# A change to a kernel

A Trainium2 kernel in Tile. Each change is traced through the code before it is run; then its result is given, and at the end why.

## The inputs

From the reference program:

~~~python
D_MODEL = 1024
BATCH = 1
SEQ = 512
DEPTH = 2
CHUNK = 64
N_META = 16
Q_BLOCK = 128
N_A = max(1, DEPTH // 2)
N_B = DEPTH - N_A
N_HEADS = 8
A_HEAD_DIM = D_MODEL // N_HEADS
A_KV_HEADS = 2
IDX_HEADS = 8
IDX_DIM = 64
TOPK_MAX = 256
A_Q = N_HEADS * A_HEAD_DIM
A_KV = A_KV_HEADS * A_HEAD_DIM
A_IDXQ = IDX_HEADS * IDX_DIM
A_SPLITS = [A_Q, A_Q + A_KV, A_Q + 2 * A_KV, A_Q + 2 * A_KV + A_IDXQ,
            A_Q + 2 * A_KV + A_IDXQ + IDX_DIM]
A_IN = A_Q + 2 * A_KV + A_IDXQ + IDX_DIM + IDX_HEADS
B_HEAD_DIM = D_MODEL // (2 * N_HEADS)
B_V_DIM = 2 * B_HEAD_DIM
B_Q = 2 * N_HEADS * B_HEAD_DIM
B_KV = 2 * N_HEADS * B_HEAD_DIM + N_HEADS * B_V_DIM
REL_BUCKETS = 32
REL_MAX_DIST = 128
D_FF = 2816
CONV_W = 3
EPS = 1e-6
NEG_INF = -1e30
FAR_CHUNK = 1 << 30
kernel_name = "yoco_dsa_diffattn_convffn_trunk"
_drawn_inputs = setup_inputs
def setup_inputs(seed: int = 0) -> dict:
    key = jax.random.key(seed)
    ks = jax.random.split(key, 26)
    f32 = jnp.float32
    def nrm(k, shape, scale):
        return jax.random.normal(k, shape, f32) * scale
    def gain(k, shape):
        return 1.0 + 0.05 * jax.random.normal(k, shape, f32)
    return {
        "x": nrm(ks[0], (BATCH, SEQ, D_MODEL), 1.0),
        "meta_tokens": nrm(ks[1], (N_META, D_MODEL), 1.0),
        "rel_table": nrm(ks[2], (REL_BUCKETS, N_HEADS), 0.5),
        "ln_attn_g": gain(ks[3], (DEPTH, D_MODEL)),
        "ln_ffn_g": gain(ks[4], (DEPTH, D_MODEL)),
        "w_in_a": nrm(ks[5], (N_A, D_MODEL, A_IN), D_MODEL ** -0.5),
        "w_o_a": nrm(ks[6], (N_A, A_Q, D_MODEL), A_Q ** -0.5),
        "qn_a": gain(ks[7], (N_A, A_HEAD_DIM)),
        "kn_a": gain(ks[8], (N_A, A_HEAD_DIM)),
        "kv_norm_g": gain(ks[9], (D_MODEL,)),
        "w_kv_b": nrm(ks[10], (D_MODEL, B_KV), D_MODEL ** -0.5),
        "kn_b": gain(ks[11], (B_HEAD_DIM,)),
        "w_q_b": nrm(ks[12], (N_B, D_MODEL, B_Q), D_MODEL ** -0.5),
        "qn_b": gain(ks[13], (N_B, B_HEAD_DIM)),
        "lam_q1": nrm(ks[14], (N_B, B_HEAD_DIM), 0.1),
        "lam_k1": nrm(ks[15], (N_B, B_HEAD_DIM), 0.1),
        "lam_q2": nrm(ks[16], (N_B, B_HEAD_DIM), 0.1),
        "lam_k2": nrm(ks[17], (N_B, B_HEAD_DIM), 0.1),
        "subln_b": gain(ks[18], (N_B, B_V_DIM)),
        "w_o_b": nrm(ks[19], (N_B, N_HEADS * B_V_DIM, D_MODEL), (N_HEADS * B_V_DIM) ** -0.5),
        "w_up": nrm(ks[20], (DEPTH, D_MODEL, 2 * D_FF), D_MODEL ** -0.5),
        "conv_w": nrm(ks[21], (DEPTH, CONV_W, 2 * D_FF), CONV_W ** -0.5),
        "conv_b": nrm(ks[22], (DEPTH, 2 * D_FF), 0.01),
        "w_down": nrm(ks[23], (DEPTH, D_FF, D_MODEL), D_FF ** -0.5),
    }
def setup_inputs(seed=0):
    import zlib
    import numpy as np
    out = dict(_drawn_inputs(seed))
    spreads = {}
    factors = {'qn_a': 4.619,
     'kn_a': 4.793,
     'lam_q1': 200.0,
     'conv_b': 4.514,
     'kn_b': 3.111,
     'qn_b': 3.179,
     'subln_b': 2.944}
    for name, (base, spread) in spreads.items():
        noise = np.random.default_rng([zlib.crc32(name.encode()), seed]).standard_normal(out[name].shape)
        drawn = base * np.exp(spread * noise) if base else spread * noise
        out[name] = __import__('jax').numpy.asarray(drawn.astype(out[name].dtype))
    for name, factor in factors.items():
        out[name] = (out[name] * factor).astype(out[name].dtype)
    return out
~~~

## The kernel

This version passes the check below. Parts that the changes do not touch are left out, as marked.

~~~python
import heapq
import math
import concourse.bass as bass
import concourse.tile as tile
from concourse import mybir
from concourse._compat import with_exitstack
from concourse.masks import make_identity
F32 = mybir.dt.float32
F32R = mybir.dt.float32r
AF = mybir.ActivationFunctionType
OP = mybir.AluOpType
PSUM = bass.MemoryType.PSUM
# ... lines 13 to 15 left out
T = 528
NM = 16
NB = 4
HN = (272, 256)
# ... lines 20 to 27 left out
C_G = 0
# ... lines 29 to 45 left out
    def tile(self, shape, dt, tag, name, bufs=None):
        return self.p.tile(shape, dt, tag=tag, name=name, bufs=self.b[tag])
class Weights:
    RAW = 3
    RING = {"w": 3, "s": 2}
    def __init__(self, nc, pool, par):
        self.nc, self.pool, self.par = nc, pool, par
        self.units, self.loads, self.raw, self.out = [], [], {}, {}
        self.loaded = self.scaled = self.ready = self.taken = self.freed = 0
        self.held = {"w": 0, "s": 0}
        self.sums, self.summed = {}, 0
        self.extra = None
    def add(self, src, n=8, m=128, g=None, lo="v", fold=None):
        self.units.append(("c", (len(self.loads),), n, m, lo))
        self.loads.append((src, n, m, g, fold))
    def add_pair(self, a, b):
        r = (len(self.loads), len(self.loads) + 1)
        for kind in ("G", "S12", "S34", "A22"):
            self.units.append((kind, r, 8, 128, "p" if kind == "A22" else "v"))
        for src in (a, b):
            self.loads.append((src, 8, 128, None, None))
    def load(self):
        src, n, m, g, fold = self.loads[self.loaded]
        raw = self.pool.tile([128, 8, 128], F32, tag="raw", name="raw", bufs=self.RAW)
        dst = raw[:, :n, :m]
        self.nc.sync.dma_start(dst if fold is None else dst.rearrange("p (a k) c -> p a k c", a=fold), src)
        self.raw[self.loaded] = raw
        self.loaded += 1
    def scale(self):
        src, n, m, g, fold = self.loads[self.scaled]
        if g is not None:
# ... lines 77 to 81 left out
    def add_up(self):
        kind, rs = self.units[self.summed][:2]
        if self.ring(kind) == "s":
            g, v = (self.raw[r] for r in rs)
            t = self.extra.tile([128, 8, 128], F32, tag="S", name="S", bufs=2)
            add = self.nc.gpsimd.tensor_tensor
            if kind == "S12":
                add(t[:, 0:4], v[:, 0:4], v[:, 4:8], op=OP.add)
                add(t[:, 4:8], t[:, 0:4], g[:, 0:4], op=OP.subtract)
                self.s2 = t[:, 4:8]
            else:
                add(t[:, 0:4], g[:, 0:4], v[:, 0:4], op=OP.subtract)
                add(t[:, 4:8], g[:, 4:8], self.s2, op=OP.subtract)
            self.sums[self.summed] = t
        self.summed += 1
    def can_add_up(self):
# ... lines 98 to 100 left out
        if self.ring(kind) == "s":
            return self.extra is not None and rs[-1] < self.scaled and len(self.sums) < 2
        return True
    def split(self):
        nc = self.nc
        kind, rs, n, m, lo = self.units[self.ready]
        ring = self.ring(kind)
        pool, tag = (self.pool, "") if ring == "w" else (self.extra, "s")
        if ring == "s":
            r = self.sums.pop(self.ready)
# ... lines 111 to 115 left out
        hi = pool.tile([128, 8, 128], F32R, tag=tag + "hi", name="hi", bufs=self.RING[ring])
        lt = pool.tile([128, 8, 128], F32R, tag=tag + "lo", name="lo", bufs=self.RING[ring])
        nc.scalar.copy(hi[:, :n, :m], r)
        eng = nc.vector if lo == "v" else nc.gpsimd
        eng.tensor_tensor(lt[:, :n, :m], r, hi[:, :n, :m].bitcast(F32), op=OP.subtract)
# ... lines 121 to 123 left out
        self.out[self.ready] = (hi, lt)
        self.held[ring] += 1
        self.ready += 1
    def can_split(self):
# ... lines 128 to 131 left out
        if ring == "s" and self.extra is None:
# ... lines 133 to 160 left out
class Trunk:
# ... lines 162 to 167 left out
    def pool(self, name, bufs=1, space=None):
        kw = {} if space is None else {"space": space}
        return self.tc.tile_pool(name=name, bufs=bufs, **kw)
    def pe(self, us):
        self.clock += us
        if self.bg is not None:
# ... lines 174 to 177 left out
    def poll(self):
        while self.later and self.later[0][0] <= self.clock:
            heapq.heappop(self.later)[2]()
        while self.bg is not None and self.credit > 0:
# ... lines 182 to 190 left out
    def fill(self, us):
        end = self.clock + us
        while self.filler is not None and self.clock < end:
            try:
                if next(self.filler) is False:
# ... lines 196 to 201 left out
    def drain(self):
        while self.filler is not None:
            c = self.clock
            self.fill(1e6)
            assert self.filler is None or self.clock > c, "filler is blocked"
    def run(self, gen):
        for _ in gen:
            self.poll()
    def mm(self, out, w, x, k, s, kw=0, kx=0, m=128, start=0, first=False, last=False):
        c0 = start if s == 0 else 0
# ... lines 212 to 215 left out
        for p, (wi, xi) in enumerate(((0, 0), (0, 1), (1, 0))):
# ... lines 217 to 219 left out
    def lin(self, x, evac, n=8, m=128, start=0, halves=(0, 1), w=None, kw=0, kx=0, done=True, tag="sp"):
        if w is None:
# ... lines 222 to 230 left out
    def halves(self, name):
        return tuple(self.ps.tile([128, 512], F32, tag="one", name=name) for _ in range(2))
# ... lines 233 to 237 left out
    def setup(self):
# ... lines 239 to 255 left out
        for s in (1, 0):
            c = slice(HO[s], HO[s] + HN[s])
# ... lines 258 to 283 left out
    def plan_weights(self):
        a, add = self.a, self.wt.add
        add(a["w_in"][16][:, :, 0:72], m=72)
        for j in range(4):
            add(a["w_in"][12 + j], lo="v" if j < 2 else "p")
        for j in range(8, 12):
            add(a["w_in"][j], lo="p")
        for j in range(8):
            add(a["w_in"][j], lo="p")
        wo = a["w_o_a"].rearrange("(a m) p k c -> a p m k c", m=2)
        for g in range(2):
            for j in range(4):
                add(wo[j][:, :, 4 * g:4 * g + 4, :], lo="p" if g == 0 else "v", fold=2)
        self.plan_ffn(0)
        for p in range(4):
            for src, j, g in self.project_order(p):
                add(a[src][j], g=C_G + 8 * g)
        for m in range(KC):
            add(a["w_o_b"][m][:, 0:6, :], n=6)
        wo = a["w_o_b"].rearrange("(a m) p k c -> a p m k c", m=4)
        for j in range(2):
            add(wo[j][:, :, 6:8, :], fold=4)
        self.plan_ffn(1)
    def project_order(self, p):
        return [("w_kv", p, 2), ("w_kv", 4 + p, 2), ("w_q", p, 3), ("w_q", 4 + p, 3),
                ("w_kv", 8 + 2 * p, 2), ("w_kv", 9 + 2 * p, 2)]
    PARTS = ((0, 6), (6, 12), (12, 17), (17, 22))
    PLAIN = 2
    def plan_ffn(self, l):
        wu, wd = self.a["w_up"][l], self.a["w_down"][l]
        for f in range(NF):
            if f < self.PLAIN:
                for e in range(2):
                    self.wt.add(wu[f + NF * e])
            else:
                self.wt.add_pair(wu[f], wu[f + NF])
            for f0, f1 in self.PARTS:
                if f == (f1 if f1 < NF else NF - 1):
                    for m in range(KC):
                        self.wt.add(wd[m][:, f0:f1, :], n=f1 - f0)
    def table(self, func, after=None):
        src = self.warm[:, 0:1] if after is None else after
        self.nc.scalar.activation(self.warm[:src.shape[0], 1:2], src, func, scale=0.0)
    def lam(self, tmp):
        nc, par = self.nc, self.par
        lam = tmp.tile([128, 4], F32, name="lam")
        junk = tmp.tile([128, 64], F32, name="junk")
        for s in range(2):
            c = C_LAM + 128 * s
            nc.vector.tensor_tensor_reduce(out=junk, in0=par[:, c:c + 64], in1=par[:, c + 64:c + 128],
                                           scale=1.0, scalar=0.0, op0=OP.mult, op1=OP.add,
                                           accum_out=lam[:, s:s + 1])
        nc.scalar.activation(lam[:, 0:2], lam[:, 0:2], AF.Exp)
        nc.vector.tensor_sub(lam[:, 2:3], lam[:, 1:2], lam[:, 0:1])
        nc.vector.tensor_scalar(self.nlam, lam[:, 2:3], 1.0, -LAM_INIT, op0=OP.mult, op1=OP.add)
    HALF_REL = ((0, 512), (512, NREL))
    def bias_table(self, ps, tmp):
        nc = self.nc
        b = ps.tile([128, 1024], F32, tag="sp", name="btab")
        for (c0, c1), oh in zip(self.HALF_REL, self.oh):
            row = tmp.tile([8, T], F32, tag="q", name="brow", bufs=16)
            n = c1 - c0
            nc.tensor.matmul(b[:8, c0:c0 + n], self.tab, oh[:, :n], start=True, stop=True)
            nc.vector.tensor_scalar(row[:, :n], b[:8, c0:c0 + n], -1.0, None, op0=OP.mult)
            nc.gpsimd.dma_start(self.nbias[:, :, c0:c1], row[:, None, :n].to_broadcast([8, 128, n]))
        self.pe(2.2)
        big = tmp.tile([64, 64], F32, name="big")
        nc.gpsimd.memset(big, BIG)
        nc.gpsimd.dma_start(
            bass.AP(tensor=self.nbias.tensor, offset=self.nbias.offset + 127 + 464,
                    ap=[[NREL - 1, 64], [128 * NREL, 8], [1, 64]]), big[:, None, :].to_broadcast([64, 8, 64]))
        nc.gpsimd.dma_start(
            self.mbias, bass.AP(tensor=self.nbias.tensor, offset=self.nbias.offset + 127 + 400,
                                ap=[[NREL - 1, 16], [128 * NREL, 8], [1, 16]]))
    def bias(self, pool, i, h, bufs):
        if i < 0:
            return self.mbias[:, h, :]
        k = n_keys(i)
        t = pool.tile([128, T], F32, tag="nb", name="nb", bufs=bufs)
        self.nc.sync.dma_start(
            t[:, :k], bass.AP(tensor=self.nbias.tensor,
                              offset=self.nbias.offset + h * 128 * NREL + 127 + 528 - k,
                              ap=[[NREL - 1, 128], [1, k]]))
        return t[:, :k]
    def xtile(self, s):
        n = HN[s] + 8 * s
        full = tuple(self.X.tile([128, 8, n], F32R, tag=f"x{w}{s}", name=f"x{w}{s}") for w in "hl")
        return tuple(t[:, :, 8 * s:] for t in full) + full
    def add_h(self, m, ps, s, start=0, whole=False):
        c0 = start if s == 0 else HO[1]
        c1 = T if s == 1 or whole else HN[0]
        self.nc.vector.tensor_tensor(self.h[m][:, c0:c1], ps[:, 240 + c0:240 + c1], self.h[m][:, c0:c1], op=OP.add)
    def norm_sum(self, tmp, s, m, start=0):
        nc = self.nc
        c0, n = (start, HN[s] - start) if s == 0 else (HO[s], HN[s])
        acc = self.acc[s][:, :n]
        if m == 0:
            nc.scalar.activation(acc, self.h[m][:, c0:c0 + n], AF.Square)
        else:
# ... lines 383 to 389 stand in the diff
        w = n // nt
        def stats():
            st = ps.tile([128, 512], F32, tag="one", name="st")
            for c in range(nt):
                nc.tensor.matmul(st[:w, 2 * c:2 * c + 2], self.acc[s][:, c * w:(c + 1) * w], self.ones,
                                 start=True, stop=True)
            r = tmp.tile([128, 16], F32, tag="nr", name="nr", bufs=2)
            nc.scalar.activation(r[:w, 0:2 * nt], st[:w, 0:2 * nt], AF.Sqrt, bias=self.eps[:w], scale=1.0 / D)
            nc.vector.reciprocal(r[:w, 8:8 + 2 * nt], r[:w, 0:2 * nt])
            self.pe(0.214 * nt)
            self.defer(0.5 * gap, lambda: apply(r))
        def apply(r):
            R = ps.tile([128, 512], F32, tag="one", name="R")
            for c in range(nt):
                nc.tensor.transpose(R[:, c * w:(c + 1) * w], r[:w, 8 + 2 * c:9 + 2 * c].to_broadcast([w, 128]),
                                    self.ident[:w, :w])
            self.pe(0.107 * nt)
            dst[s] = self.xtile(s)
            xh, xl = dst[s][:2]
            o = c0 - HO[s]
            for m in range(KC):
                xf = tmp.tile([128, T], F32, tag=self.xx[0], name="nxf", bufs=self.xx[1])
                hm = self.h[m][:, c0:c0 + n]
                if g is None:
                    nc.vector.tensor_tensor(xf[:, :n], hm, R[:, :n], op=OP.mult)
# ... lines 415 to 422 stand in the diff
        st = self.ps.tile([128, 512], F32, tag="one", name="stk")
        rhs = self.ones if groups == 1 else self.ind
        for c in range(6):
            self.nc.tensor.matmul(st[:88, 2 * c:2 * c + 2], sq[:, 88 * c:88 * (c + 1)], rhs, start=True, stop=True)
        self.pe(6 * 0.214)
        return st
    def query_stats(self, sq, rhs, blocks=range(-1, NB)):
        st = self.ps.tile([128, 512], F32, tag="one", name="stq")
        for b in blocks:
            c0, n = q_cols(b)
            c = 2 * b if b >= 0 else 8
            self.nc.tensor.matmul(st[:n, c:c + 2], sq[:, c0:c0 + n], rhs, start=True, stop=True)
        self.pe(len(blocks) * 0.214)
        return st
    def replicate(self, tmp, r, groups):
        nc = self.nc
        R = self.ps.tile([128, 1024], F32, tag="sp", name="Rk")
        if groups > 1:
            w = 128 // groups
            ex = tmp.tile([128, 6, 128], F32, tag="ex", name="ex")
            nc.gpsimd.tensor_scalar(ex[:88].rearrange("p c (g w) -> p c g w", g=groups),
                                    r[:88, :, :, None].to_broadcast([88, 6, groups, w]), 1.0, 1.0,
                                    op0=OP.mult, op1=OP.mult)
        for c in range(6):
            src = r[:88, c, 0:1].to_broadcast([88, 128]) if groups == 1 else ex[:88, c, :]
            nc.tensor.transpose(R[:, 248 + 88 * c:336 + 88 * c], src, self.ident[:88, :88])
        self.pe(6 * 0.107)
        return R[:, 248:776]
    def values(self, vp, vf, tag, dst, bufs=1):
        nc = self.nc
        vt = self.ps.tile([128, 1024], F32, tag="sp", name="vt")
        for c in range(5):
            k0, n = key_chunk(c)
            nc.tensor.transpose(vt[:n, c * 128:(c + 1) * 128], vf[:, k0:k0 + n], self.ident)
        self.pe(5 * 0.107)
        vh = vp.tile([128, 5, 128], F32R, tag=tag + "h", name="vh", bufs=bufs)
        vl = vp.tile([128, 5, 128], F32R, tag=tag + "l", name="vl", bufs=bufs)
        for n, c0, c1 in ((128, 0, 4), (16, 4, 5)):
            v = vt[:n, 128 * c0:128 * c1].rearrange("p (c d) -> p c d", d=128)
            nc.scalar.copy(vh[:n, c0:c1], v)
            nc.vector.tensor_tensor(vl[:n, c0:c1], v, vh[:n, c0:c1].bitcast(F32), op=OP.subtract)
        dst.append((vh, vl))
    def mixer_a(self):
        nc, par = self.nc, self.par
        self.xx, self.tm = ("xx", 8), ("tm", 3)
        with self.pool("ap") as ap:
            A = {"ap": ap, "ps": self.ps, "x": [None, None]}
            self.start_a(A)
            self.index_a(A)
            self.attend_a(A)
    def start_a(self, A):
        nc, ap, ps, x = self.nc, A["ap"], A["ps"], A["x"]
        wt = self.wt
        self.tab = ap.tile([32, 8], F32, name="tab")
        nc.scalar.dma_start(self.tab, self.a["table"])
        self.oh = []
        for c0, c1 in self.HALF_REL:
            self.oh.append(ap.tile([32, T], F32, tag="q", name="oh", bufs=16))
            nc.scalar.dma_start(self.oh[-1][:, :c1 - c0], self.a["onehot"][:, c0:c1])
        for s in (1, 0):
            c0, n = HO[s], HN[s]
            sq = []
            for j in range(4):
                t = ap.tile([128, 2, 272], F32, tag="q", name="nsq", bufs=16)
                nc.scalar.activation(t[:, :, :n], self.hall[:, 2 * j:2 * j + 2, c0:c0 + n], AF.Square)
                sq.append(t)
            for a, b in ((0, 1), (2, 3), (0, 2)):
                nc.vector.tensor_tensor(sq[a][:, :, :n], sq[a][:, :, :n], sq[b][:, :, :n], op=OP.add)
            nc.vector.tensor_tensor(self.acc[s], sq[0][:, 0, :n], sq[0][:, 1, :n], op=OP.add)
            self.norm(ap, s, x, C_G)
            if s == 1:
                self.flush()
                wt.pump()
        jobs = [(ps.tile([128, 1024], F32, tag="sp", name="lin"), wt.take(), m, c)
                for m, c in ((72, 0), (128, NM))]
        jobs.append((self.halves("linh"), wt.take(), 128, NM))
        self.run(self.lin_many(x, jobs, 1))
        self.flush()
        self.run(self.lin_many(x, jobs, 0))
        kp, qp, qp1 = (j[0] for j in jobs)
# ... lines 503 to 508 left out
        for b in (0, 64):
            nc.vector.tensor_tensor(klst[b:b + 64], kp[0:64, 240:768], kst[0:64].bitcast(F32), op=OP.subtract)
# ... lines 511 to 519 left out
        def evac(p):
            for e in range(2):
# ... lines 522 to 527 left out
                for u, o, n, c in parts:
                    src = u[a:a + 64, o:o + n]
                    nc.scalar.copy(t[a:a + 64, c:c + n], src)
                    nc.vector.tensor_tensor(t[b:b + 64, c:c + n], src, t[a:a + 64, c:c + n].bitcast(F32),
                                            op=OP.subtract)
                qi.append(t)
# ... lines 534 to 540 left out
    def index_a(self, A):
# ... lines 542 to 545 left out
        def kv():
            for j in range(2):
# ... lines 548 to 560 left out
                def apply(kg, r):
# ... lines 562 to 566 left out
                    nc.gpsimd.tensor_tensor(kl, kg, kh.bitcast(F32), op=OP.subtract)
                    A["k"].append((kh, kl))
# ... lines 569 to 578 left out
        for i in (3, 2, 1, 0):
            K = n_keys(i)
            W[i] = ap.tile([128, K], F32, name=f"W{i}")
            for h in range(8):
# ... lines 583 to 585 left out
                for k0, k1 in self.spans(K):
                    o = ps.tile([128, 512], F32, tag="one", name="is")[:, :k1 - k0]
# ... lines 588 to 634 left out
    def queries_a(self, A, g):
        nc, ap, ps = self.nc, A["ap"], A["ps"]
        rq = A["rq"][g] = ap.tile([128, 4, 40], F32, name=f"rq{g}")
        def evac(p, hh):
# ... lines 639 to 644 left out
            nc.vector.scalar_tensor_tensor(ql, src, self.gs[:, 0:1], qh.bitcast(F32), op0=OP.mult, op1=OP.subtract)
            A["q"].append((qh, ql))
            self.defer(1.5, lambda: stats(sq, hh))
        def stats(sq, hh):
# ... lines 649 to 651 left out
            if hh == 3:
                for n, c0, c1 in ((128, 0, 32), (16, 32, 40)):
                    v = rq[:n, :, c0:c1]
# ... lines 655 to 662 left out
    def attend_a(self, A):
# ... lines 664 to 681 left out
        def prep(j):
# ... lines 683 to 691 left out
            else:
                while A["M"][i] is None:
# ... lines 694 to 700 left out
        def score(j):
# ... lines 702 to 712 left out
            for k0, k1 in self.spans(K):
                s = ps.tile([128, 512], F32, tag="one", name="sa")[:nq, :k1 - k0]
                for p, (q, k) in enumerate(((qh, kh), (qh, kl), (ql, kh))):
# ... lines 716 to 733 left out
        def wo(g):
# ... lines 735 to 745 left out
            for a in range(3):
                if a:
                    w.append(self.wt.take())
# ... lines 749 to 755 left out
            w.append(self.wt.take())
# ... lines 757 to 763 left out
        self.after_h1 = lambda: self.norm(ap, 1, self.next_x, C_G + 8)
# ... lines 765 to 771 left out
            normalise(j - 1)
            self.fill(self.GAP_A)
        normalise(3)
        for u, (g, i) in enumerate(units):
            (c0, nq), K = q_cols(i), n_keys(i)
            chunks = [4] + list(range(i + 1))
            nch = len(chunks)
            vh, vl = A["v"][g]
            pv = None
            pend = None
            if u + 1 < len(units) and units[u + 1][0] == 1 and g == 0:
                self.drain()
                self.filler = wo(0)
            if g == 1 and u == 5:
                og[1] = [tuple(self.X.tile([128, 8, HN[s]], F32R, tag=f"x{w}{s}", name=f"x{w}{s}") for w in "hl")
                         for s in range(2)]
            for t in range(max(nch + 1, 5)):
                j = 4 * (u + 1) + t
                if t < 4:
                    prep(j + 1)
                    score(j)
                if 1 <= t <= 4:
                    normalise(j - 1)
                if pend is not None:
                    ci, c, nk, ph, pl = pend
                    if pv is None:
                        pv = ps.tile([128, 512], F32, tag="one", name="pv")
                    for p, (v, pp) in enumerate(((vh, ph), (vh, pl), (vl, ph))):
                        nc.tensor.matmul(pv[:, :4 * nq], v[:nk, c, :], pp[:nk, :, :nq],
                                         start=(ci == 0 and p == 0), stop=(ci == nch - 1 and p == 2))
                    self.pe(3 * mm_cost(4 * nq))
                    pend = None
                if t < nch:
                    c = chunks[t]
                    k0, nk = key_chunk(c)
                    pt = ps.tile([128, 4, 128], F32, tag="one", name="pt")
                    for hh in range(4):
                        nc.tensor.transpose(pt[:nk, hh, :nq], P[4 * u + hh][0][:nq, k0:k0 + nk],
                                            self.ident[:nq, :nq])
                    self.pe(4 * 0.107)
                    ph = ap.tile([128, 4, 128], F32R, tag="ph", name="ph", bufs=2)
                    pl = ap.tile([128, 4, 128], F32R, tag="pl", name="pl", bufs=2)
                    nc.scalar.copy(ph[:nk, :, :nq], pt[:nk, :, :nq])
                    nc.vector.tensor_tensor(pl[:nk, :, :nq], pt[:nk, :, :nq], ph[:nk, :, :nq].bitcast(F32),
                                            op=OP.subtract)
                    pend = (t, c, nk, ph, pl)
                elif t == nch:
                    s = int(i >= 2)
                    d0 = c0 - HO[s]
                    src = pv[:, :4 * nq].rearrange("p (h q) -> p h q", q=nq)
                    oh, ol = (z[:, 0:4, d0:d0 + nq] for z in og[g][s])
                    nc.scalar.copy(oh, src)
                    nc.vector.tensor_tensor(ol, src, oh.bitcast(F32), op=OP.subtract)
                    finished.add((g, i))
                    if u == len(units) - 1:
                        j0 = 4 * u + 3
                        self.table(AF.Sqrt, P[j0][1][:, 2:3])
                self.fill(self.GAP_A)
            if g == 1 and i == 2:
                self.filler = self.chain(self.filler, wo(1))
        self.drain()
        self.flush()
    GAP_A = 0.85
    @staticmethod
    def chain(*gens):
        for g in gens:
            if g is not None:
                yield from g
    def ffn(self, l):
        nc, par, ps = self.nc, self.par, self.ps
        st0 = 0 if l == 0 else 12
        t0 = 0 if l == 0 else NM
        n = T - t0
        wt, x = self.wt, self.next_x
        cb = C_CONV + l * 176
        cnt = [0]
        self.xx, self.tm = ("ah", 8), ("c1", 2)
        mid = (st0 + T) // 2
        N = T - mid
        with self.pool("fp") as fp:
# ... lines 852 to 876 stand in the diff
            def product(w, wk, xs, xk, c0):
                out = ps.tile([128, 512], F32, tag="one", name="pr")[:, :N]
                for k in range(4):
                    for p, (wi, xi) in enumerate(((0, 0), (0, 1), (1, 0))):
                        nc.tensor.matmul(out, w[wi][:, wk + k, :], xs[xi][:, xk + k, c0:c0 + N],
                                         start=(k == 0 and p == 0), stop=(k == 3 and p == 2))
                    self.pe(3 * mm_cost(N))
                    self.poll()
                return out
            def up_pair(f):
                def small(name):
                    return fp.tile([128, 264], F32, tag="p", name=name, bufs=8)[:, :N]
                def add(out, p, q, eng=nc.vector):
                    eng.tensor_tensor(out, p, q, op=OP.add)
                x0, x1 = x[0][2:], x[1][2:]
                ug, uv = (fp.tile([128, T], F32, tag=t, name=t, bufs=1 + (t == "uv")) for t in ("ug", "uv"))
                G = wt.take()
                P1 = product(G, 0, x0, 0, st0)
                p1 = small("p1")
                nc.scalar.copy(p1, P1)
                P2 = product(G, 4, x0, 4, st0)
                wt.done()
                add(ug[:, st0:mid], P2, p1)
                S12 = wt.take()
                P5 = product(S12, 0, TT[0], 0, 0)
                p5 = small("p5")
                nc.scalar.copy(p5, P5)
                P6 = product(S12, 4, TT[1], 0, 0)
                wt.done("s")
                u2 = small("u2")
                add(u2, P6, p1)
                u4 = small("u4")
                add(u4, u2, p5, nc.gpsimd)
                S34 = wt.take()
                P7 = product(S34, 0, TT[2], 0, 0)
                u3 = small("u3")
                add(u3, P7, u2)
                add(uv[:, mid:T], u3, p5, nc.gpsimd)
                P3 = product(S34, 4, x1, 4, mid - 264)
                wt.done("s")
                add(ug[:, mid:T], P3, u4)
                evac(ug, f, 0, 0)
                A22 = wt.take()
                P4 = product(A22, 0, TT[3], 0, 0)
                wt.done()
                add(uv[:, st0:mid], P4, u3)
                evac(uv, f, 1, 0)
            def evac(u, f, e, off=240):
                j = f + NF * e
                w0, w1, w2, b = (par[:, cb + 44 * q + j:cb + 44 * q + j + 1] for q in range(4))
                t = fp.tile([128, T], F32, tag=f"c{e}", name=f"c{e}", bufs=2)
                nc.scalar.activation(t[:, :n], u[:, off + t0:off + T], AF.Identity, bias=b, scale=w2)
                for d, w in ((1, w1), (2, w0)):
                    z = d if l == 0 else 0
                    nc.vector.scalar_tensor_tensor(t[:, z:n], u[:, off + t0 + z - d:off + T - d], w, t[:, z:n],
                                                   op0=OP.mult, op1=OP.add)
                conv[e] = t
                if e == 1:
                    c = conv[0]
                    nc.scalar.activation(c[:, :n], c[:, :n], AF.Silu)
                    nc.vector.tensor_tensor(c[:, :n], c[:, :n], t[:, :n], op=OP.mult)
                    ah = fp.tile([128, T], F32R, tag="ah", name="ah", bufs=8)
                    al = fp.tile([128, T], F32R, tag="al", name="al", bufs=8)
# ... lines 940 to 952 stand in the diff
                    nc.scalar.copy(u[:, st0:272], out[0][:, st0:272])
                    nc.scalar.copy(u[:, 272:T], out[1][:, 0:256])
                    evac(u, j // 2, j % 2, 0)
                else:
                    evac(out, j // 2, j % 2)
                wt.done()
            def part(t, c0, c1, o):
                return t[c0 == 272][:, 0:c1 - c0] if isinstance(t, tuple) else t[:, o:o + c1 - c0]
            def block(t, w, f, k, cols, first, last):
                for p, (wi, ai) in enumerate(((0, 0), (0, 1), (1, 0))):
                    for c0, c1, o in cols:
                        nc.tensor.matmul(part(t, c0, c1, o), w[wi][:, k, :], acts[f][ai][:, c0:c1],
                                         start=(first and p == 0), stop=(last and p == 2))
                for c0, c1, o in cols:
                    self.pe(3 * mm_cost(c1 - c0))
                self.poll()
            cols = ((272, 528, 512), (0, 272, 240)) if l == 0 else ((0, 512, 0),)
            def add(t, m, cols, squares):
                for c0, c1, o in cols:
                    hv = self.h[m][:, t0 + c0:t0 + c1]
                    nc.vector.tensor_tensor(hv, part(t, c0, c1, o), hv, op=OP.add)
                    if squares:
                        self.norm_sum(fp, int(c0 == 272), m)
            def down(f0, f1):
                last = f1 == NF
                squares = last and l == 0
                nf = f1 - f0
                def new():
                    cnt[0] += 1
                    if cnt[0] % 2:
                        t = ps.tile([128, 1024], F32, tag="sp", name="dn")
                    elif l == 1:
                        t = ps.tile([128, 512], F32, tag="one", name="dn")
                    else:
                        t = self.halves("dn")
                    return t, wt.take()
                groups = [(0, 1), (2,), (3,), (4,), (5,), (6, 7)] if last else [(m,) for m in range(KC)]
                for grp in groups:
                    tw = [new() for _ in grp]
                    passes = [[c] for c in cols] if squares and grp == (6, 7) else [cols]
                    if grp == (6, 7) and l == 1:
                        for (t, w), m in zip(tw, grp):
                            for k in range(nf):
                                block(t, w, f0 + k, k, cols, k == 0, k == nf - 1)
                            finish(t, m)
                        continue
                    for ci, cc in enumerate(passes):
                        for k in range(nf):
                            for t, w in tw:
                                block(t, w, f0 + k, k, cc, k == 0, k == nf - 1)
                        for (t, w), m in zip(tw, grp):
                            add(t, m, cc, squares)
                            if l == 1 and last:
                                nc.sync.dma_start(self.out[m * 128:(m + 1) * 128, :], self.h[m][:, NM:T])
                            if ci == len(passes) - 1:
                                wt.done()
                        if squares and grp == (6, 7) and ci == 0:
                            self.norm(fp, 1, self.next_x)
            def finish(t, m):
                add(t, m, cols, False)
                nc.sync.dma_start(self.out[m * 128:(m + 1) * 128, :], self.h[m][:, NM:T])
# ... lines 1014 to 1020 stand in the diff
                for e in range(2 if f < self.PLAIN else 0):
                    if (f, e) != (1, 0):
                        self.run(self.lin(x, lambda u, f=f, e=e: evac(u, f, e), start=st0, tag="sp"))
                for f0, f1 in self.PARTS[:-1]:
                    if f == f1:
                        down(f0, f1)
            if l == 0:
                self.table(AF.Sqrt, conv[0][:, 0:1])
            down(*self.PARTS[-1])
            self.flush()
            wt.extra = None
    def mixer_b(self):
        self.xx, self.tm = ("xx", 4), ("tm", 2)
        with self.pool("bp") as bp:
            self.bp = bp
            self.norm(bp, 0, self.next_x)
            self.xb = self.next_x
            self.unit = -1
            self.att = [{"of": None} for _ in range(4)]
            self.run(self.project(0))
            self.lam(bp)
            self.filler = self.chain(self.project(1), self.project(2), self.project(3), self.wo_first())
            self.fill(self.LEAD_B)
            self.next_x = [None, None]
            self.attend_b()
            self.finish_out(3, (0,))
            self.drain()
            self.flush()
            self.split_out(3, (0,))
            self.run(self.wo_last(0))
            for _ in range(2):
                self.wt.done()
    def project(self, p):
        nc, bp, par, x, r = self.nc, self.bp, self.par, self.xb, self.att[p]
        kg, sqs, st = {}, {}, {}
        rq = r["rq"] = bp.tile([128, 4, 20], F32, tag="rq", name="rq", bufs=2)
        rk = bp.tile([128, 3, 24], F32, tag="rk", name="rk", bufs=1)
        def evac_k(src, m):
            src = src[:, 240:768]
            kg[m] = bp.tile([128, T], F32, tag="kg", name="kg", bufs=2)
            sq = bp.tile([128, T], F32, tag="sq", name="sq", bufs=2)
            nc.scalar.activation(sq, src, AF.Square)
            nc.scalar.mul(kg[m], src, par[:, C_KB:C_KB + 1])
            self.defer(1.5, lambda: stats_k(m, sq))
        def stats_k(m, sq):
            st = self.token_stats(sq, 2)
            nc.vector.tensor_copy(rk[:88, 0, 12 * m:12 * m + 12], st[:88, 0:12])
        def evac_q(src, m):
            src = src[:, 240:768]
            sq = bp.tile([128, T], F32, tag="sq", name="sq", bufs=2)
            for e in range(2):
                a, b = 64 * e, 64 - 64 * e
                t = bp.tile([128, T], F32R, tag="qst", name="qst", bufs=6)
                gs = self.gs[a:a + 64, 1:2]
                nc.scalar.mul(t[a:a + 64], src[a:a + 64], gs)
                if e == 1:
                    nc.scalar.activation(sq, src, AF.Square)
                nc.vector.scalar_tensor_tensor(t[b:b + 64], src[a:a + 64], gs, t[a:a + 64].bitcast(F32),
                                               op0=OP.mult, op1=OP.subtract)
                r["q", m, e] = t
            self.defer(1.5, lambda: stats_q(m, sq))
        def stats_q(m, sq):
            st = self.query_stats(sq, self.ind)
            nc.vector.tensor_copy(rq[:, 3, 8 * m:8 * m + 8], st[:, 0:8])
            nc.vector.tensor_copy(rq[:16, 3, 16 + 2 * m:18 + 2 * m], st[:16, 8:10])
            if m == 1:
                roots()
        def roots():
            for n, c0, c1 in ((128, 0, 16), (16, 16, 20)):
                v = rq[:n, :, c0:c1]
                nc.scalar.activation(v[:, 0], v[:, 3], AF.Sqrt, bias=self.eps[:n], scale=1.0 / 64)
            nc.scalar.activation(rk[:88, 1], rk[:88, 0], AF.Sqrt, bias=self.eps[:88], scale=1.0 / 64)
            for n, c0, c1 in ((128, 0, 16), (16, 16, 20)):
                v = rq[:n, :, c0:c1]
                nc.vector.reciprocal(v[:, 1], v[:, 0])
            nc.vector.reciprocal(rk[:88, 2], rk[:88, 1])
            if p >= 2:
                self.finish_roots(p - 2)
            self.table(AF.Exp, rk[:88, 2, 0:1])
            for m in range(2):
                self.defer(1.5 + 2.0 * m, lambda m=m: apply_k(m))
        def apply_k(m):
# ... lines 1103 to 1106 left out
            for e in range(2):
# ... lines 1108 to 1111 left out
                nc.vector.tensor_tensor(kl[a:a + 64], kg[m][a:a + 64], t[a:a + 64].bitcast(F32), op=OP.subtract)
# ... lines 1113 to 1120 left out
        if p == 0:
            w = [self.wt.take() for _ in range(2)]
            t = [self.ps.tile([128, 1024], F32, tag="sp", name="lin") for _ in range(2)]
# ... lines 1124 to 1145 left out
    def attend_b(self):
        nc, bp, ps = self.nc, self.bp, self.ps
        units = self.UNITS
        N = len(units)
        order = [(u, i, m) for u, (p, e, s) in enumerate(units) for job in self.JOBS[s] for i, ms in job for m in ms]
        pos = {k: j for j, k in enumerate(order)}
# ... lines 1152 to 1175 left out
        def scores(u, i, ms):
# ... lines 1177 to 1184 left out
            if both:
                tile_ = ps.tile([128, 512], F32, tag="one", name="sb")
            for m in ms:
# ... lines 1188 to 1199 left out
                for k0, k1 in self.spans(K):
                    if both:
                        o = tile_[:nq, K * m:K * (m + 1)]
# ... lines 1203 to 1212 left out
                dst = r["ss"][:nq, 0, c:c + 1] if m == 0 else sm[:nq, 5:6]
                nc.scalar.activation(xx[:nq, :K], xx[:nq, :K], AF.Exp, bias=sm[:nq, w + 1:w + 2], scale=-1.0,
                                     accum_out=dst)
                xs.append(xx)
# ... lines 1217 to 1227 left out
        def open_pair(p):
            r = self.att[p]
            for _ in range(1000):
# ... lines 1231 to 1234 left out
            r["of"] = bp.tile([128, 2, T], F32, tag="of", name="of", bufs=4)
        def stage(u):
            if u >= N:
# ... lines 1238 to 1254 left out
        for _ in stage(0):
            self.fill(G)
        for u, (p, e, s) in enumerate(units):
# ... lines 1258 to 1264 left out
            for t in range(len(chunks) + 1):
                next(nxt, None)
                self.fill(0.5 * G)
                if pend is not None:
                    c, ph, pl, q0 = pend
                    nk = key_chunk(c)[1]
                    if pv is None:
                        pv = ps.tile([128, 512], F32, tag="one", name="pv")
                    for z, (v, y) in enumerate(((vh, ph), (vh, pl), (vl, ph))):
# ... lines 1274 to 1276 left out
                if t < len(chunks):
# ... lines 1278 to 1292 left out
                    nc.vector.tensor_tensor(pl[:nk, q0:n], pt[:nk, q0:n], ph[:nk, q0:n].bitcast(F32), op=OP.subtract)
# ... lines 1294 to 1297 left out
            for _ in nxt:
                self.fill(0.5 * G)
        self.unit = N
# ... lines 1301 to 1305 left out
    def finish_sums(self, p, halves=(1, 0)):
        nc, bp, r = self.nc, self.bp, self.att[p]
        of, ss = r["of"], r["ss"]
# ... lines 1309 to 1318 left out
        for n, c0, c1 in ((128, 2 * i0 + 2, 2 * i1 + 2), (16, 0, 2)):
            if n == 16 and 0 not in halves:
                continue
            v = ss[:n, :, c0:c1]
            nc.vector.scalar_tensor_tensor(v[:, 2], v[:, 0], EPS, v[:, 0], op0=OP.mult, op1=OP.mult)
            nc.vector.scalar_tensor_tensor(v[:, 2], v[:, 1], 1.0 / 128, v[:, 2], op0=OP.mult, op1=OP.add)
    def finish_roots(self, p, halves=(1, 0)):
        nc, r = self.nc, self.att[p]
        of, ss = r["of"], r["ss"]
        i0, i1 = (0 if 0 in halves else 2), (NB if 1 in halves else 2)
        for n, c0, c1 in ((128, 2 * i0 + 2, 2 * i1 + 2), (16, 0, 2)):
            if n == 16 and 0 not in halves:
                continue
            v = ss[:n, :, c0:c1]
# ... lines 1333 to 1346 left out
        for j, (s, e) in enumerate((s, e) for s in halves for e in range(2)):
            self.defer(1.5 + 0.7 * j, lambda e=e, s=s: scale(e, s))
    def split_out(self, p, halves=(1, 0)):
        nc = self.nc
        for s in halves:
            dst = self.y[s][0][:, 2 * p:2 * p + 2, :]
            src = self.att[p]["of"][:, :, HO[s]:HO[s] + HN[s]]
            nc.scalar.copy(dst, src)
            nc.gpsimd.tensor_tensor(self.y[s][1][:, 2 * p:2 * p + 2, :], src, dst.bitcast(F32), op=OP.subtract)
# ... lines 1356 to 1359 left out
    def wo_first(self):
# ... lines 1361 to 1379 left out
        self.ws = [self.wt.take() for _ in range(2)]
        yield from self.wo_last(1)
        self.norm(self.bp, 1, self.next_x, C_G + 32)
# ... lines 1383 to 1444 left out
~~~

## The check

Each version is built for the chip and then run in the instruction-level simulator with its race detector on. The run must end, and the outputs must be finite and agree with the reference within bounds. A version can fail by a data race, a semaphore race, a deadlock, NaN or inf, wrong values, a read of memory that it has not written, or a refusal by the build. The simulator fills memory that was never written with NaN and refuses most reads of bytes that still belong to an earlier tile. Tile gives a tile its slot at its first write; tiles of one tag take their slots in the order in which the code first writes them, while other ready work may be reordered; a deadlock over slots is found when the kernel is built.

## Change 1, to the kernel above

~~~diff
--- before.py
+++ after.py
@@ -383,7 +383,7 @@
             sq = tmp.tile([128, T], F32, tag=self.tm[0], name="nsq", bufs=self.tm[1])
             nc.scalar.activation(sq[:, :n], self.h[m][:, c0:c0 + n], AF.Square)
             nc.vector.tensor_tensor(acc, acc, sq[:, :n], op=OP.add)
-    def norm(self, tmp, s, dst, g=None, start=0, gap=1.0):
+    def norm(self, tmp, s, dst, g=None, start=0, gap=1.0, keep=None):
         nc, ps = self.nc, self.ps
         c0, n = (start, HN[s] - start) if s == 0 else (HO[s], HN[s])
         nt = 2 if s == 1 else 4
@@ -415,8 +415,10 @@
                 else:
                     nc.vector.scalar_tensor_tensor(xf[:, :n], hm, self.par[:, g + m:g + m + 1], R[:, :n],
                                                    op0=OP.mult, op1=OP.mult)
+                if keep is not None:
+                    keep.append(xf)
                 nc.scalar.copy(xh[:, m, o:o + n], xf[:, :n])
-                eng = nc.vector if m % 3 == 0 else nc.gpsimd
+                eng = nc.vector if m % 3 == 0 and keep is None else nc.gpsimd
                 eng.tensor_tensor(xl[:, m, o:o + n], xf[:, :n], xh[:, m, o:o + n].bitcast(F32), op=OP.subtract)
         self.defer(gap, stats)
     def token_stats(self, sq, groups):
@@ -852,25 +854,32 @@
             acts, conv = {}, {}
             wt.extra = fp
             TT = [tuple(fp.tile([128, 4, 264], F32R, name=f"T{w}{j}") for w in "hl") for j in range(4)]
+            B, xf = {}, []
+            def pair_tile(name):
+                return fp.tile([128, T], F32, tag="al", name=name, bufs=8)[:, :2 * N].rearrange("p (k c) -> p k c", k=2)
+            def join(c0, c1, o0):
+                for g in range(2):
+                    for r in range(2):
+                        if (g, r) not in B:
+                            B[g, r] = pair_tile("b")
+                        k = slice(4 * r + 2 * g, 4 * r + 2 * g + 2)
+                        hi, lo = (x[1][2 + z][:, k, c0:c1].bitcast(F32) for z in range(2))
+                        nc.gpsimd.tensor_tensor(B[g, r][:, :, o0:o0 + c1 - c0], hi, lo, op=OP.add)
             def sums():
                 for z in range(2):
                     nc.scalar.copy(x[1][2 + z][:, :, 0:8], x[0][2 + z][:, :, 264:272])
-                def tile_(tag):
-                    return fp.tile([128, T], F32, tag=tag, name="b", bufs=8)[:, :2 * N].rearrange(
-                        "p (k c) -> p k c", k=2)
+                join(mid - 264, 8, 0)
+                def sub(out, p, q):
+                    nc.vector.tensor_tensor(out, p, q, op=OP.subtract)
                 for g in range(2):
-                    b = {}
-                    for r in range(2):
-                        for c in range(2):
-                            k = slice(4 * r + 2 * g, 4 * r + 2 * g + 2)
-                            hi, lo = ((x[0][2 + z][:, k, st0:mid] if c == 0 else x[1][2 + z][:, k, mid - 264:264])
-                                      for z in range(2))
-                            t = b[r, c] = tile_("ah")
-                            (nc.vector if c else nc.gpsimd).tensor_tensor(t, hi.bitcast(F32), lo.bitcast(F32), op=OP.add)
-                    t = [tile_("al") for _ in range(4)]
-                    terms = ((b[0, 1], b[0, 0]), (b[1, 1], t[0]), (b[1, 1], b[0, 1]), (b[1, 0], t[1]))
-                    for j, (p, q) in enumerate(terms):
-                        nc.vector.tensor_tensor(t[j], p, q, op=OP.subtract)
+                    t = [pair_tile("t") for _ in range(4)]
+                    for kk in range(2):
+                        sub(t[0][:, kk], B[g, 0][:, kk], xf[2 * g + kk][:, :N])
+                    sub(t[1], B[g, 1], t[0])
+                    for kk in range(2):
+                        sub(t[3][:, kk], xf[4 + 2 * g + kk][:, :N], t[1][:, kk])
+                    sub(t[2], B[g, 1], B[g, 0])
+                    for j in range(4):
                         hi, lo = (TT[j][z][:, 2 * g:2 * g + 2, :N] for z in range(2))
                         nc.scalar.copy(hi, t[j])
                         nc.vector.tensor_tensor(lo, t[j], hi.bitcast(F32), op=OP.subtract)
@@ -940,13 +949,15 @@
                     nc.scalar.copy(ah[:, :n], c[:, :n])
                     nc.vector.tensor_tensor(al[:, :n], c[:, :n], ah[:, :n].bitcast(F32), op=OP.subtract)
                     acts[f] = (ah, al)
-            self.norm(fp, 0, x, C_G + 8 * (1 if l == 0 else 4), st0)
+            self.norm(fp, 0, x, C_G + 8 * (1 if l == 0 else 4), st0, keep=xf)
             first = [(ps.tile([128, 1024], F32, tag="sp", name="lin"), wt.take(), 128, st0) for _ in range(2)]
             first.append((self.halves("linh"), wt.take(), 128, st0))
             wt.pump()
             self.run(self.lin_many(x, first, 1))
             self.flush()
+            join(8, 264, 272 - mid)
             self.run(self.lin_many(x, first, 0))
+            sums()
             for j, (out, *_) in enumerate(first):
                 if isinstance(out, tuple):
                     u = fp.tile([128, T], F32, tag="uv", name="u", bufs=2)
@@ -1014,7 +1025,6 @@
                 wt.done()
             if l == 0:
                 self.next_x = [None, None]
-            sums()
             for f in range(1, NF):
                 if f >= self.PLAIN:
                     up_pair(f)
~~~

### Trace

1. Hunks in order.
 - `norm` gains `keep=None`.
 - In `apply`, `keep.append(xf)` stores each `nxf` tile (tag `self.xx[0]`). With `keep` set, every `xl` subtraction goes to GpSimd.
 - In `ffn`, `B, xf`, `pair_tile` (tag `al`, 8 slots) and `join` are new. `sums` is rewritten: the second-half sums live in `B`, and the first-half operands come from `xf` in tag `ah`.
 - The norm call passes `keep=xf`. `join(8, 264, 272 - mid)` goes before the half-0 `lin_many`, and `sums()` goes right after it.
 - The later `sums()` is removed.

2. Column ranges: does `B` get fully written before it is read? For l=0, st0=0, so `mid = (st0 + T) // 2` = 264 and N = 264. `join(8, 264, 8)` writes columns 8..263 and `join(0, 8, 0)` writes 0..7, a total of 264. For l=1, st0=12, mid=270, N=258. `join(8, 264, 2)` writes 2..257, and `join(6, 8, 0)` writes 0..1, a total of 258. Both calls use the same tiles through `if (g, r) not in B`. Every element is covered.

3. Sources of `join`. `x[1][2 + z]` is the full tile, of width 256+8 = 264. Its columns 8..263 are written by the norm of half 1, which was flushed at the end of the mixer and which `lin_many(x, first, 1)` also needs. Columns 0..7 come from `nc.scalar.copy(x[1][2 + z][:, :, 0:8], x[0][2 + z][:, :, 264:272])`, which stands in `sums` before `join(mid - 264, 8, 0)`. For l=1 the norm writes `x[0]` from column o=12 to 271, so 264..271 exist. The early join reads only from column 8. No unwritten bytes are read here.

4. `xf` indices. `apply` appends for m = 0..7, so eight entries exist once `self.flush()` has run `stats` and then `apply`; `lin_many(x, first, 0)` needs the same `x[0]`. Each tile holds n = 272−st0 columns: 272 or 260. `xf[...][:, :N]` reads 264 or 258 of them, tokens st0..mid−1, which is exactly the old `x[0][2 + z][:, k, st0:mid]`. The offset is right because `xf` starts at c0=st0.

5. Algebra. Old terms: t0 = b01−b00, t1 = b11−t0, t2 = b11−b01, t3 = b10−t1, with chunk k = 4r+2g+kk. New: `B[g, 0]` has k = 2g+kk and stands for b01; `xf[2 * g + kk]` is b00; `B[g, 1]` is b11; `xf[4 + 2 * g + kk]` is b10. For g=1, kk=1: xf[3] and xf[7] against B chunks 3 and 7. All four terms match. `xf` is the fp32 value that hi and lo split, gain included, so it differs from hi+lo only by rounding. The values agree.

6. Slots of `ah`. The norm uses ("ah", 8), so eight kept tiles fill the tag completely. Does anything write a ninth before the last read? `fp` is newly opened, `lin_many` evacuates nothing into `ah`, and the first `ah = fp.tile(...)` of the activations is in `evac` with e=1, reached in the `for j, (out, *_)` loop after `sums()`. By then all reads of `xf` are already in the code. Activation 0 merely waits for them. No cycle arises, since the sums depend on neither `evac` nor its products.

7. Slots of `al`. Four B tiles plus four t tiles of g=0 make eight. For g=1 four more are first written, in the order t[0], t[1], t[3], t[2], while B[1,0] and B[1,1] are live until `sub(t[2], B[g, 1], B[g, 0])`. Could t[3] wait for B[1,0]? Only under a strict rotation would its slot be B[1,0]'s. The allocator takes slots from a free pool: B[0,0], B[0,1] and the four g=0 t tiles are released by work of g=0 alone, giving six candidates for four tiles. The first-half `t` tiles end with the `lo` subtraction, which needs only the `TT` copies. So the g=1 tiles can all be placed. Activation `al` tiles come later in code order, after all twelve. Size is T·4 = 2112 bytes either way, so pool space does not grow.

8. Engine legality. `join` runs on GpSimd with SBUF inputs bitcast to F32 and an SBUF output. The `xl` subtraction moved to GpSimd reads `xf` and `xh`, both SBUF; the PSUM tile `R` is read only by VectorE when it forms `xf`. The Trainium skill's PSUM page bars GpSimd from PSUM, and neither instruction touches it. The `sub` calls have `[128, N]` or `[128, 2, N]` on all sides, starting at partition 0. The views fit: 2N = 528 or 516 columns of a 528 tile.

9. Ordering. The front-column copy now follows the half-0 matmuls in code and still precedes `up_pair`, whose P3 reads `x1` from `mid - 264`. GpSimd writes B and VectorE reads it; Tile derives these waits from tile accesses, as well as the one between the ScalarE copy into `x[1]` and the second join. Could GpSimd's cores reading another core's partitions matter? Each join keeps its partitions, and core k reads its own 16, so the hazard in the skill's GPSIMD page does not apply. The removed late `sums()` carried no handwritten wait.

10. PSUM. `first` holds two `sp` tiles and two `one` tiles while `sums` runs. `sums` allocates no PSUM and makes no call to `pe`, so evacuation is delayed, not blocked. Deferred work cannot add `al` or `ah` tiles between, since `flush` preceded.

11. Names. `sub` is local to `sums`; `xf` in `apply` is that function's own, and the ffn list is reached as `keep`. The other norm calls leave `keep` at None, with the old engine choice. Fresh `B` and `xf` are made on each `ffn` call.

12. Forecast: no fault found. The riskiest new access is the g=1 `t` tiles sharing `al` with the live B[1,*]; it closes on the six slots released by g=0. The second is `xf` held in all eight `ah` slots, closed by `sums()` standing before the evacuation loop. The version is expected to pass.

Verdict before the run: it passes the check (chance of passing: 86 in 100).

### Result

The version passed the check.

## Why change 1 passed

A near version deadlocked:

~~~text
DeadlockException: Deadlock detected!
Tile ah_3650 (needed by I-3652, InstTensorCopy from kernel.py::949) is waiting for a slot of tag 'ah' (without tag= or offset=, a tile's tag is its name) of pool 'fp' (bufs=8); all of that tag's slots are held by nxf_3477, nxf_3481, nxf_3485, nxf_3489, nxf_3493, nxf_3497, nxf_3501, nxf_3505.
Tile hi_3851 (needed by I-3853, InstTensorCopy from kernel.py::118) is waiting for a slot of tag 'shi' of pool 'fp' (bufs=2); all of that tag's slots are held by hi_3658, hi_3662.
[cut]
~~~

From that version to this one:

~~~diff
--- before.py
+++ after.py
@@ -958,4 +958,5 @@
             join(8, 264, 272 - mid)
             self.run(self.lin_many(x, first, 0))
+            sums()
             for j, (out, *_) in enumerate(first):
                 if isinstance(out, tuple):
@@ -1025,5 +1026,4 @@
             if l == 0:
                 self.next_x = [None, None]
-            sums()
             for f in range(1, NF):
                 if f >= self.PLAIN:
~~~

The weakest place is tag `ah`. `keep.append(xf)` keeps all eight `nxf` tiles of the half-0 norm readable, and `bufs=8` gives the tag no ninth slot. The next tile there is `ah` of activation 0, written by `nc.scalar.copy(ah[:, :n], c[:, :n])` in the loop over `first`. The line that keeps this right is `sums()` directly before that loop: the last reads of `xf` precede the first need for a ninth slot.

In the near version `sums()` stood after the loop. Its message shows `ah_3650` waiting while eight `nxf` tiles hold every slot. Their release needs the subtractions of `sums`, which write `t` tiles of tag `al`. Activation 0's `al` is earlier in that tag's order and is computed from `ah`, so `t` waits for `al`, `al` for `ah`, and `ah` for `t`. The `ah` wait is printed; the `al` link is likely. The `shi` wait fits as a consequence: the S products that free those slots read `TT`, which `sums` fills.

The deciding rule is the stated Tile one: tiles of one tag are first written in code order. With the early call, `t` precedes the activation's `al`. Four B tiles and four `t` tiles fill `al`; work of g=0 alone frees six slots before g=1 needs four.

The trace in hindsight. Step 6 decided it: eight kept tiles fill `ah`, and the ninth is written only after `sums()`. Step 12 ranked this second, behind the `al` slots of g=1, though the near version's message names `ah`. Step 6 did not trace the `al` order that ties a late `sums()` to activation 0.

Step 7 rested on slots coming from a free pool rather than a strict rotation; under rotation the third g=1 tile, `t[3]`, would have met the live B[1,0]. The pass settles that doubt for the build, and the simulator run bears out the values argued in steps 2 to 5. Nothing was run on a chip.

To carry over. When a change keeps a norm's temporaries alive for a later reader, count them against the tag's `bufs` and check that the reader stands in the code before the next tile of that tag. Check also the tag the reader writes: a tile earlier in that tag's order may depend on the blocked one.
